# Load semaphores for the first x tile, and the Activation engine's waits on them

A Trainium2 kernel in raw Bass, reviewed for correctness before it was run.

## The reference

~~~python
import math
import jax, jax.numpy as jnp
from jax import lax
import numpy as np
D_MODEL = 1024
BATCH = 1
SEQ = 512
DEPTH = 2
DEC_BATCH = 1
DEC_SEQ = 512
PAST_LEN = 128
N_MIXERS = 2
N_A_LAYERS = (DEPTH + 1) // 2
N_B_LAYERS = DEPTH // 2
HEAD_DIM = 64
DILATION_PAIRS = ((128, 1), (512, 4), (2048, 16))
N_GROUPS_A = len(DILATION_PAIRS)
HEADS_PER_GROUP = 4
N_HEADS_A = N_GROUPS_A * HEADS_PER_GROUP
ATTN_WIDTH = N_HEADS_A * HEAD_DIM
CHUNK = 128
GATE_WIDTH = D_MODEL
N_SPATIAL_GROUPS = 8
SPATIAL_GROUP_WIDTH = GATE_WIDTH // N_SPATIAL_GROUPS
D_FF = 2816
CONV_WIDTH = 3
EPS = 1e-6
NEG_INF = -1e30
kernel_name = 'hybrid_dilated_attn_chunk_gmlp_encoder'
def rmsnorm(x, g):
    xf = x.astype(jnp.float32)
    y = xf * lax.rsqrt(jnp.mean(xf * xf, axis=-1, keepdims=True) + EPS)
    return (y * g.astype(jnp.float32)).astype(x.dtype)
def alibi_slopes(n):
    return jnp.exp2(-8.0 * jnp.arange(1, n + 1, dtype=jnp.float32) / n)
def _dilated_group(q, k, v, r, half, slopes):
    B, S, H, Dh = q.shape
    L = S // r
    blk = half
    nblk = -(-L // blk)
    Lp = nblk * blk
    pad = Lp - L
    def by_residue(t):
        return t.reshape(B, L, r, H, Dh).transpose(0, 2, 1, 3, 4)
    qr, kr, vr = by_residue(q), by_residue(k), by_residue(v)
    qb = jnp.pad(qr, ((0, 0), (0, 0), (0, pad), (0, 0), (0, 0))).reshape(B, r, nblk, blk, H, Dh)
    def windows(t):
        tp = jnp.pad(t, ((0, 0), (0, 0), (blk, pad + blk), (0, 0), (0, 0)))
        parts = [tp[:, :, o * blk:o * blk + Lp].reshape(B, r, nblk, blk, H, Dh) for o in range(3)]
        return jnp.concatenate(parts, axis=3)
    kw, vw = windows(kr), windows(vr)
    s = jnp.einsum('brnihd,brnmhd->brnhim', qb, kw, preferred_element_type=jnp.float32) * (Dh ** -0.5)
    qi = jnp.arange(blk)[:, None]
    km = jnp.arange(3 * blk)[None, :]
    rel = km - blk - qi
    key_pos = jnp.arange(nblk)[:, None] * blk - blk + jnp.arange(3 * blk)[None, :]
    valid = (jnp.abs(rel) <= half)[None] & ((key_pos >= 0) & (key_pos < L))[:, None, :]
    dist = (r * jnp.abs(rel)).astype(jnp.float32)
    s = s - slopes.astype(jnp.float32)[:, None, None] * dist
    s = jnp.where(valid[:, None], s, NEG_INF)
    lse = jax.nn.logsumexp(s, axis=-1)
    p = jnp.exp(s - lse[..., None]).astype(v.dtype)
    o = jnp.einsum('brnhim,brnmhd->brnihd', p, vw)
    o = o.reshape(B, r, Lp, H, Dh)[:, :, :L].transpose(0, 2, 1, 3, 4).reshape(B, S, H, Dh)
    lse = lse.transpose(0, 1, 2, 4, 3).reshape(B, r, Lp, H)[:, :, :L].transpose(0, 2, 1, 3).reshape(B, S, H)
    return o, lse
def dilated_attention_mixer(h, w_qkv, g_q, g_k, w_o):
    B, S, _ = h.shape
    qkv = h @ w_qkv
    q, k, v = jnp.split(qkv, 3, axis=-1)
    q = rmsnorm(q.reshape(B, S, N_HEADS_A, HEAD_DIM), g_q)
    k = rmsnorm(k.reshape(B, S, N_HEADS_A, HEAD_DIM), g_k)
    v = v.reshape(B, S, N_HEADS_A, HEAD_DIM)
    slopes = alibi_slopes(N_HEADS_A)
    outs, lses = [], []
    for g, (w, r) in enumerate(DILATION_PAIRS):
        sl = slice(g * HEADS_PER_GROUP, (g + 1) * HEADS_PER_GROUP)
        o, l = _dilated_group(q[:, :, sl], k[:, :, sl], v[:, :, sl], r, w // (2 * r), slopes[sl])
        outs.append(o)
        lses.append(l)
    alpha = jax.nn.softmax(jnp.stack(lses, axis=0), axis=0)
    o = jnp.concatenate([outs[g] * alpha[g][..., None].astype(outs[g].dtype) for g in range(N_GROUPS_A)], axis=2)
    return o.reshape(B, S, ATTN_WIDTH) @ w_o
def chunk_gmlp_mixer(h, w_in, g_v, w_s, b_s, w_out):
    B, S, _ = h.shape
    z = jax.nn.gelu(h @ w_in)
    u, v = jnp.split(z, 2, axis=-1)
    v = rmsnorm(v, g_v)
    vc = v.reshape(B, S // CHUNK, CHUNK, N_SPATIAL_GROUPS, SPATIAL_GROUP_WIDTH)
    s = jnp.einsum('gpq,bnqgc->bnpgc', w_s, vc) + b_s.T[:, :, None]
    return (u * s.reshape(B, S, GATE_WIDTH)) @ w_out
def conv_gated_ffn(h, w_up, conv_w, conv_b, w_down):
    a = h @ w_up
    C = a.shape[-1]
    a = lax.conv_general_dilated(a, conv_w[:, None, :].astype(a.dtype), window_strides=(1,),
                                 padding=((CONV_WIDTH // 2, CONV_WIDTH // 2),),
                                 dimension_numbers=('NWC', 'WIO', 'NWC'),
                                 feature_group_count=C) + conv_b
    gate, val = jnp.split(a, 2, axis=-1)
    return (jax.nn.silu(gate) * val) @ w_down
def trunk(x, attn_norm_g, attn_w_qkv, attn_q_norm_g, attn_k_norm_g, attn_w_o,
          gmlp_norm_g, gmlp_w_in, gmlp_v_norm_g, gmlp_w_spatial, gmlp_b_spatial, gmlp_w_out,
          ffn_norm_g, ffn_w_up, ffn_conv_w, ffn_conv_b, ffn_w_down):
    for i in range(DEPTH):
        j = i // N_MIXERS
        if i % N_MIXERS == 0:
            x = x + dilated_attention_mixer(rmsnorm(x, attn_norm_g[j]), attn_w_qkv[j],
                                            attn_q_norm_g[j], attn_k_norm_g[j], attn_w_o[j])
        else:
            x = x + chunk_gmlp_mixer(rmsnorm(x, gmlp_norm_g[j]), gmlp_w_in[j], gmlp_v_norm_g[j],
                                     gmlp_w_spatial[j], gmlp_b_spatial[j], gmlp_w_out[j])
        x = x + conv_gated_ffn(rmsnorm(x, ffn_norm_g[i]), ffn_w_up[i], ffn_conv_w[i], ffn_conv_b[i], ffn_w_down[i])
    return x
def setup_inputs(seed: int = 0) -> dict:
    key = jax.random.key(seed)
    ks = jax.random.split(key, 18)
    f32 = jnp.float32
    def nrm(k, shape, scale):
        return jax.random.normal(k, shape, f32) * scale
    def gain(k, shape):
        return 1.0 + 0.02 * jax.random.normal(k, shape, f32)
    return {
        'x_prompt': nrm(ks[0], (BATCH, SEQ, D_MODEL), 1.0),
        'x_sample': nrm(ks[1], (DEC_BATCH, DEC_SEQ, D_MODEL), 1.0),
        'attn_norm_g': gain(ks[2], (N_A_LAYERS, D_MODEL)),
        'attn_w_qkv': nrm(ks[3], (N_A_LAYERS, D_MODEL, 3 * ATTN_WIDTH), D_MODEL ** -0.5),
        'attn_q_norm_g': gain(ks[4], (N_A_LAYERS, HEAD_DIM)),
        'attn_k_norm_g': gain(ks[5], (N_A_LAYERS, HEAD_DIM)),
        'attn_w_o': nrm(ks[6], (N_A_LAYERS, ATTN_WIDTH, D_MODEL), ATTN_WIDTH ** -0.5),
        'gmlp_norm_g': gain(ks[7], (N_B_LAYERS, D_MODEL)),
        'gmlp_w_in': nrm(ks[8], (N_B_LAYERS, D_MODEL, 2 * GATE_WIDTH), D_MODEL ** -0.5),
        'gmlp_v_norm_g': gain(ks[9], (N_B_LAYERS, GATE_WIDTH)),
        'gmlp_w_spatial': nrm(ks[10], (N_B_LAYERS, N_SPATIAL_GROUPS, CHUNK, CHUNK), CHUNK ** -0.5),
        'gmlp_b_spatial': gain(ks[11], (N_B_LAYERS, N_SPATIAL_GROUPS, CHUNK)),
        'gmlp_w_out': nrm(ks[12], (N_B_LAYERS, GATE_WIDTH, D_MODEL), GATE_WIDTH ** -0.5),
        'ffn_norm_g': gain(ks[13], (DEPTH, D_MODEL)),
        'ffn_w_up': nrm(ks[14], (DEPTH, D_MODEL, 2 * D_FF), D_MODEL ** -0.5),
        'ffn_conv_w': nrm(ks[15], (DEPTH, CONV_WIDTH, 2 * D_FF), CONV_WIDTH ** -0.5),
        'ffn_conv_b': nrm(ks[16], (DEPTH, 2 * D_FF), 0.02),
        'ffn_w_down': nrm(ks[17], (DEPTH, D_FF, D_MODEL), D_FF ** -0.5),
    }
def reference(x_prompt, x_sample, attn_norm_g, attn_w_qkv, attn_q_norm_g, attn_k_norm_g, attn_w_o,
              gmlp_norm_g, gmlp_w_in, gmlp_v_norm_g, gmlp_w_spatial, gmlp_b_spatial, gmlp_w_out,
              ffn_norm_g, ffn_w_up, ffn_conv_w, ffn_conv_b, ffn_w_down):
    y_prompt = trunk(x_prompt, attn_norm_g, attn_w_qkv, attn_q_norm_g, attn_k_norm_g, attn_w_o,
                     gmlp_norm_g, gmlp_w_in, gmlp_v_norm_g, gmlp_w_spatial, gmlp_b_spatial, gmlp_w_out,
                     ffn_norm_g, ffn_w_up, ffn_conv_w, ffn_conv_b, ffn_w_down)
    y_sample = trunk(x_sample, attn_norm_g, attn_w_qkv, attn_q_norm_g, attn_k_norm_g, attn_w_o,
                     gmlp_norm_g, gmlp_w_in, gmlp_v_norm_g, gmlp_w_spatial, gmlp_b_spatial, gmlp_w_out,
                     ffn_norm_g, ffn_w_up, ffn_conv_w, ffn_conv_b, ffn_w_down)
    return (y_prompt, y_sample)
_drawn_inputs = setup_inputs
def setup_inputs(seed=0):
    import zlib
    import numpy as np
    out = dict(_drawn_inputs(seed))
    spreads = {}
    factors = {'attn_norm_g': 8.0,
     'attn_q_norm_g': 8.0,
     'attn_k_norm_g': 8.0,
     'gmlp_norm_g': 3.43,
     'gmlp_v_norm_g': 24.827,
     'gmlp_b_spatial': 24.855,
     'ffn_conv_b': 11.968,
     'ffn_norm_g': 8.0}
    for name, (base, spread) in spreads.items():
        noise = np.random.default_rng([zlib.crc32(name.encode()), seed]).standard_normal(out[name].shape)
        drawn = base * np.exp(spread * noise) if base else spread * noise
        out[name] = __import__('jax').numpy.asarray(drawn.astype(out[name].dtype))
    for name, factor in factors.items():
        out[name] = (out[name] * factor).astype(out[name].dtype)
    return out
~~~

## The kernel before

This version failed with a semaphore race:

~~~text
SemaphoreRace: Activation (I-10877) waits for semaphore $113 x_first_ld >= 16, which can be met by SP (I-201) (incremented it to 16) and also by SP (I-202) (incremented it to 32): on hardware the wait may pass after either.
~~~

Parts that the change does not touch are left out, as marked.

~~~python
from contextlib import ExitStack
import concourse.bass as bass
from concourse import mybir
F32 = mybir.dt.float32
F32R = mybir.dt.float32r
ACT = mybir.ActivationFunctionType
ALU = mybir.AluOpType
AX_X = mybir.AxisListType.X
ds = bass.ds
P = 128
D = 1024
S = 512
KD = D // P
NS = 2
HD = 64
AW = 768
KO = AW // P
R = 4
FF = 2816
FT = FF // P
NLAYER = 2
EPS = 1e-6
QK_TILES = 2 * KO
VH = AW // 2
GH = D // 2
NT = S // P
SLOPES = [2.0 ** (-8.0 * (h + 1) / 12) for h in range(12)]
KEYS = S + 2 * P
NUNIT = NS * 4 * R
UP_QK = 0
UP_U = UP_QK + QK_TILES * NS
DN_QKN = 0
DN_WO = DN_QKN + QK_TILES * NS
DN_ST2 = DN_WO + KD * NS
DN_WOUT = DN_ST2 + 4
WT_QK = 0
WT_WO = WT_QK + QK_TILES
WT_U = WT_WO + KD
WT_WOUT = WT_U + KD
P1, P2, P6, P5, P7, P3, P4 = range(7)
A11, A12, A21, A22, S1, S2, S4, S3 = range(8)
WEIGHT = (A11, A12, S2, S1, S3, S4, A22)
OPENS = (True, True, False, True, False, False, False)
NOP = 7
NUP = FT
PLAIN = 3
NWIN = NUP - PLAIN
HALFK = 4
ORDER = tuple((j, q) for j in range(NUP) for q in range(4 if j < PLAIN else NOP))
POS = {jq: n for n, jq in enumerate(ORDER)}
NENT = len(ORDER)
RING = 4
READY = {P1: 4, P5: 5, P2: 9, P6: 10, P3: 11, P7: 12, P4: 13}
NB = 13
NADD = 4 * PLAIN + 3 * NWIN
NSWEEP = 2
NTILE = NSWEEP * FT
GROUPS = tuple((4 * w + m, s) for w in range(NSWEEP) for s in range(NS) for m in range(4))
# ... lines 59 to 61 left out
BANKS = 4
def build(nc, xT, w_qkv, w_o, w_in, w_out, w_up, w_down, wsT, bs, vec, dist, squares, yT):
    with ExitStack() as ctx:
        def sem(name):
            return ctx.enter_context(nc.semaphore(name))
# ... lines 67 to 72 left out
        at = base
        ident, at = place("ident", [P, P], F32, at)
        heads1, at = place("heads1", [P, P], F32, at)
        ones, at = place("ones", [P, P], F32, at)
        heads1_r, at = place("heads1_r", [P, P], F32R, at)
        NV = vec.shape[1]
        v_sb, at = place("vectors", [P, NV], F32, at)
        eps, at = place("eps", [P, 2], F32, at)
        rstd_col, at = place("rstd_col", [P, NS, NT], F32, at)
        vss, at = place("v_sumsq", [P, NS, NT, 2], F32, at)
        vrs, at = place("v_rstd", [P, NS, NT], F32, at)
        smax, at = place("score_max", [P, 3, 4], F32, at)
        at = -(-at // 64) * 64
        rstd, at = place("rstd", [P, NS, S], F32, at)
        sumsq, at = place("sumsq", [P, NS, S], F32, at)
        sq_low, _ = place("sq_low", [P, S], F32R, at)
        sq, at = place("sq", [P, S], F32, at)
        x, at = place("x", [P, KD, NS, S], F32, at)
        act1_at = at
        act1h, at = place("act1h", [P, KD, NS, S], F32R, at)
        act1l, at = place("act1l", [P, KD, NS, S], F32R, at)
        act2_at = at
        act2h, at = place("act2h", [P, KD, NS, S], F32R, at)
        act2l, at = place("act2l", [P, KD, NS, S], F32R, at)
        r_at = at
        KB = 1024
        actP = (act1h, act1l)
        actQ = (act2h, act2l)
        qk, at = place("qk", [P, QK_TILES, NS, S], F32, act2_at)
        vt, at = place("v_tokens", [P, NS, NT, AW], F32, at)
        assert at == r_at + 8 * KB
        w_at = at
        dist_at = w_at + 18 * KB
        qwh, at = place("qwh", [P, 2, KD, P], F32R, w_at)
        qwl, at = place("qwl", [P, 2, KD, P], F32R, at)
        qws, at = place("qws", [P, 2, KD, P], F32, at)
        assert at == w_at + 24 * KB
        sq_high, at = place("sq_high", [P, S], F32R, at)
        assert at <= nc.sbuf_usable_end
        vwh, at = place("vwh", [P, 4, VH], F32R, act2_at)
        vwl, at = place("vwl", [P, 4, VH], F32R, at)
        vws, at = place("vws", [P, 4, VH], F32, at)
        xsq, _ = place("xsq", [P, 4, NS, S], F32, act2_at + QK_TILES * NS * S * 4)
        v_diag, _ = place("v_diagonals", [P, NS, NT, P], F32, w_at + 8 * KB)
        dist_sb, _ = place("dist_sb", [P, 9, P], F32, dist_at)
        owh, at = place("owh", [P, 2, KO, P], F32R, w_at)
        owl, at = place("owl", [P, 2, KO, P], F32R, at)
        ows, at = place("ows", [P, 2, KO, P], F32, at)
        tail1 = act1_at + KO * NS * S * 4
        z_sb, _ = place("z", [P, 2, KEYS], F32, tail1)
        z2_sb = rstd[:].rearrange("p s n -> p (s n)")[:, 0:KEYS]
        z_first = [place(f"z_first{q}", [P, KEYS], F32, w_at + 8 * q * KB)[0] for q in range(2)]
        xsum, _ = place("xsum", [P, 2, S], F32, tail1)
        pT, _ = place("pT", [P, 2, KEYS], F32, tail1 + KD * NS * S * 4)
        ffn_mem = []
        for layer, u_at, d_at in ((0, act2_at, act1_at), (1, act1_at, act2_at)):
            n = f"{layer}"
            raw = [place("raw0" + n, [P, 4, HALFK, P], F32, r_at + 26 * KB)[0],
                   place("raw1" + n, [P, 4, HALFK, P], F32, d_at + 56 * KB)[0]]
            spl_at = (0, 4, 8, 12) if layer == 0 else (16, 20, 0, 4)
            spl = [place(f"spl{n}{q}", [P, 2, HALFK, P], F32R, r_at + a * KB)[0] for q, a in enumerate(spl_at)]
            sums, _ = place("sums" + n, [P, 4, HALFK, P], F32, r_at + (16 if layer == 0 else 8) * KB)
            b_at = {P1: d_at, P2: d_at + 16 * KB, P5: d_at + 32 * KB, P6: u_at, P7: u_at + 16 * KB,
                    P3: u_at + 32 * KB, P4: u_at + 48 * KB}
            bh = [place(f"bh{n}{q}", [P, HALFK, S], F32R, b_at[q])[0] for q in range(NOP)]
            bl = [place(f"bl{n}{q}", [P, HALFK, S], F32R, b_at[q] + 8 * KB)[0] for q in range(NOP)]
            yg, _ = place("gate_out" + n, [P, NS, S], F32, d_at + 48 * KB)
            hb, _ = place("hidden" + n, [P, NS, S], F32, d_at + 52 * KB)
            dg, _ = place("diagonals" + n, [P, NS, NT, P], F32, d_at + 40 * KB)
            tile = []
            for q in range(4):
                hh, at = place(f"hid_h{n}{q}", [P, NS, S], F32R, d_at + q * 12 * KB)
                hw, _ = place(f"hid_w{n}{q}", [P, NS, S], F32, at)
                hl, at = place(f"hid_l{n}{q}", [P, NS, S], F32R, at)
                wh, at = place(f"down_h{n}{q}", [P, S], F32R, at)
                ww, _ = place(f"down_w{n}{q}", [P, S], F32, at)
                wl, at = place(f"down_l{n}{q}", [P, S], F32R, at)
                tile.append(dict(hh=hh, hw=hw, hl=hl, wh=wh, ww=ww, wl=wl))
            ffn_mem.append(dict(raw=raw, spl=spl, sums=sums, bh=bh, bl=bl, yg=yg, hb=hb, dg=dg, tile=tile))
        t1, u2 = rstd[:, 0], rstd[:, 1]
        hidden = nc.dram_tensor("hidden_kept", (NLAYER, FT, P, NS, S), F32).ap()
        x_kept = nc.dram_tensor("x_kept", (NLAYER, KD, P, NS * S), F32).ap()
        u_sb, at = place("u", [P, KD, NS, S], F32, act1_at)
        gv_sb, at = place("gv_tokens", [P, NS, NT, D], F32, at)
        gw, at = place("gw", [P, 4, 2, GH], F32R, r_at)
        gwh, gwl = gw[:, :, 0], gw[:, :, 1]
        u_first_ld = [place(f"u_first_ld{q}", [P, KD, P], F32, act1_at + (2 + 3 * q) * NS * S * 4)[0]
                      for q in range(2)]
        u_first = [place(f"u_first{q}", [P, 2, KD, P], F32R, act1_at + (3 + 3 * q) * NS * S * 4)[0]
                   for q in range(2)]
        squares2 = ffn_mem[0]["yg"]
        mwh, at = place("mwh", [P, 2, KD, P], F32R, r_at)
        mwl, at = place("mwl", [P, 2, KD, P], F32R, at)
        ws_sb, at = place("ws_sb", [P, KD, P], F32, r_at + 18 * KB)
        bs_sb, at = place("bs_sb", [P, KD, P], F32, at)
        gws, _ = place("gws", [P, 4, GH], F32, at)
        mws, at = place("mws", [P, 2, KD, P], F32, at)
        assert at <= nc.sbuf_usable_end
        bank = ctx.enter_context(nc.psum_tensor("bank", [P, 8, S], F32))
        bank_flat = bank[:].rearrange("p b n -> p (b n)")
        G_ATTN, G_GMLP, G_FFN, G_V, G_QK = 0, 8, 16, 32, 40
        CW, CB = 52, 52 + NLAYER * 3 * 2 * FT
        def col(c):
            return v_sb[:, ds(c, 1)]
        const_ld = sem("const_ld")
        taps_ld = sem("taps_ld")
        mat_ld = sem("mat_ld")
        dist_ld = sem("dist_ld")
        gml_ld = sem("gml_ld")
        x_ld = [sem(f"x_ld{k}") for k in range(KD)]
        x_first_ld = sem("x_first_ld")
        x_first_hi = sem("x_first_hi")
        x_first_lo = sem("x_first_lo")
        eps_set = sem("eps_set")
        up_mm = sem("up_mm")
        up_ev = sem("up_ev")
        dn_mm = sem("dn_mm")
        dn_ev = sem("dn_ev")
        qk_ld = [sem(f"qk_ld{q}") for q in range(2)]
        wt_ld = [sem(f"wt_ld{q}") for q in range(2)]
        wt_hi = sem("wt_hi")
        wt_split = sem("wt_split")
        vs_ld = [sem(f"vs_ld{q}") for q in range(4)]
        vs_hi = sem("vs_hi")
        vs_split = sem("vs_split")
        vs_used = sem("vs_used")
        v_mm = sem("v_mm")
        v_ev = sem("v_ev")
        raw_ld = [sem(f"raw_ld{q}") for q in range(2)]
        w_sum = sem("w_sum")
        sp_hi = sem("sp_hi")
        sp_lo = sem("sp_lo")
        prod = sem("prod")
        st_col = sem("st_col")
        st_root = sem("st_root")
        st_rec = sem("st_rec")
        st_diag = sem("st_diag")
        st_row = sem("st_row")
        st_copy = sem("st_copy")
        b_gain = sem("b_gain")
        b_norm = sem("b_norm")
        b_norm12 = sem("b_norm12")
        b_t = sem("b_t")
        b_hi = sem("b_hi")
        b_lo = sem("b_lo")
        cp_t1 = sem("cp_t1")
        cp_u2 = sem("cp_u2")
        cp_p5 = sem("cp_p5")
        c_add = sem("c_add")
        h_st = [sem(f"h_st{s}") for s in range(NS)]
        d_ld = [sem(f"d_ld{q}") for q in range(4)]
        d_hi = sem("d_hi")
        d_lo = sem("d_lo")
        d_used = sem("d_used")
        d_mm = sem("d_mm")
        x_add = sem("x_add")
        x_out = sem("x_out")
        x_back = sem("x_back")
        xg_hi = sem("xg_hi")
        xg_lo = sem("xg_lo")
        x_nat = sem("x_nat")
        sq_done = sem("sq_done")
        sq_add = sem("sq_add")
        v_stat = sem("v_stat")
        v_root = sem("v_root")
        v_rec = sem("v_rec")
        v_dg = sem("v_dg")
        v_row = sem("v_row")
        table_ld = sem("table_ld")
        st_sqrt = sem("st_sqrt")
        heads_set = sem("heads_set")
        qn_raw = sem("qn_raw")
        qn_high = sem("qn_high")
        qn_sq = sem("qn_sq")
        qn_sqrt = sem("qn_sqrt")
        qn_rec = sem("qn_rec")
        qn_half = sem("qn_half")
        s_mm = sem("s_mm")
        z_seg = sem("z_seg")
        z_max = sem("z_max")
        z_nmax = sem("z_nmax")
        z_exp = sem("z_exp")
        z_rec = sem("z_rec")
        z_done = sem("z_done")
        t_mm = sem("t_mm")
        t_ev = sem("t_ev")
        pv_mm = sem("pv_mm")
        o_hi = sem("o_hi")
        o_lo = sem("o_lo")
        cv_mid = sem("cv_mid")
        cv_left = sem("cv_left")
        cv_done = sem("cv_done")
        silu = sem("silu")
        hid = sem("hid")
        u_gelu = sem("u_gelu")
        vv_ss = sem("vv_ss")
        vv_sum = sem("vv_sum")
        vv_sqrt = sem("vv_sqrt")
        vv_rec = sem("vv_rec")
        vv_done = sem("vv_done")
        y_f = sem("y_f")
        y_hi = sem("y_hi")
        y_lo = sem("y_lo")
        stored = sem("stored")
        block = ctx.enter_context(nc.Block())
        def u_group(t):
            return UP_U + (4 * t - 2 if t else 0)
        def gate_group(t):
            return UP_U + (4 * t + 4 if t < KD - 1 else 4 * KD - 2)
        def wout_group(r):
            return (r % 2, r // 2) if r < 4 else (r // 2, r % 2)
        def z_buf(n):
            if n < 2:
                return z_first[n][:]
            return z_sb[:, n % 3] if n % 3 < 2 else z2_sb
        def banks(j):
            z = j % 2
            return 5 * z, 5 * z + 1, 5 * z + 2, 3 + z
        def raw_landed(layer, j):
            return 32 * (layer * NUP // 2 + j // 2 + 1)
        NPASS = 4
        NSLAB = NPASS * KD
        NSLAB_V = 2 * KD
        V_ORDER = ((0, 0), (1, 1), (2, 2), (3, 3), (4, None), (5, 4), (6, None), (7, 5), (None, 6), (None, 7))
        @block.sync
        def _(sp):
            w_qk = w_qkv.rearrange("(k p) n -> p k n", p=P)
            w_o_v = w_o.rearrange("(k p) n -> p k n", p=P)
            w_in_v = w_in.rearrange("(k p) n -> p k n", p=P)
            w_out_v = w_out.rearrange("(k p) n -> p k n", p=P)
            def slabs(stage, w, c0, width, n0, halves, others):
                for sl in range(len(halves) * KD):
                    half, k = halves[sl // KD], sl % KD
                    if sl >= 4:
                        sp.wait_ge(vs_split, n0 + sl - 3)
                    sp.dma_start(stage[:, sl % 4], w[:, k, c0 + half * width:c0 + (half + 1) * width]) \
                        .then_inc(vs_ld[sl % 4], 16)
                    others(sl)
            def with_v_slab(sl):
                if sl == 0:
                    sp.dma_start(x[:, 0, 0, 0:P], xT[0, :, 0, 0:P]).then_inc(x_first_ld, 16)
                    sp.dma_start(x[:, 0, 0, P:S], xT[0, :, 0, P:S]).then_inc(x_first_ld, 16)
                    sp.dma_start(x[:, 0, 1], xT[0, :, 1]).then_inc(x_ld[0], 16)
                for k in {1: (1,), 2: (2,), 3: (3, 4, 5, 6, 7)}.get(sl, ()):
                    sp.dma_start(x[:, k], xT[k]).then_inc(x_ld[k], 16)
                if sl == 3:
                    for i, m in enumerate((ident, heads1, ones)):
                        sp.dma_start(m[:], squares[i]).then_inc(mat_ld, 16)
                if sl == 8:
                    qk_load(0)
                    qk_load(1)
            def qk_load(t):
                for h in range(2):
                    to = (h if t % 3 == 0 else 1 - h) * HD
                    c = t * P + h * HD
                    sp.dma_start(qws[:, t % 2, :, to:to + HD], w_qk[:, :, c:c + HD]).then_inc(qk_ld[t % 2], 16)
            slabs(vws, w_qk, 2 * AW, VH, 0, (0, 1), with_v_slab)
            for t in range(2, QK_TILES):
                sp.wait_ge(wt_split, t - 1)
                qk_load(t)
            sp.wait_ge(wt_split, QK_TILES)
            sp.dma_start(dist_sb[:], dist).then_inc(dist_ld, 16)
            sp.wait_ge(up_mm, UP_U)
            for q in range(2):
                sp.dma_start(ows[:, q], w_o_v[:, :, q * P:(q + 1) * P]).then_inc(wt_ld[q], 16)
            with sp.Fori(0, KD // 2 - 1) as j:
                for q in range(2):
                    sp.wait_ge(wt_split, j * 2 + (WT_WO + q + 1))
                    sp.dma_start(ows[:, q], w_o_v[:, :, ds(j * (2 * P) + (2 + q) * P, P)]).then_inc(wt_ld[q], 16)
            def raw_load(layer, j):
                wu = w_up[layer].rearrange("(k p) n -> p k n", p=P)
                if j >= 2:
                    sp.wait_ge(sp_lo, layer * NENT + POS[j - 2, A22 if j - 2 < PLAIN else P4] + 1)
                for m in range(2):
                    c = m * FF + j * P
                    sp.dma_start(ffn_mem[layer]["raw"][j % 2][:, 2 * m:2 * m + 2].rearrange("p q k n -> p (q k) n"),
                                 wu[:, :, c:c + P]).then_inc(raw_ld[j % 2], 16)
            def store(layer, j):
                for s in (1, 0):
                    sp.wait_ge(hid, (layer * NUP + j) * 2 + 2 - s)
                    sp.dma_start(hidden[layer, j, :, s], ffn_mem[layer]["hb"][:, s]).then_inc(h_st[s], 16)
            def tile_used(eng, layer, n):
                w, k = n // FT, n % FT
                if k == FT - 1:
                    eng.wait_ge(d_mm, layer * len(GROUPS) + 8 * w + 8)
                else:
                    eng.wait_ge(d_used, (layer * NSWEEP + w) * (FT - 1) + k + 1)
            def tile_load(layer, n):
                w, k = n // FT, n % FT
                if n >= 4:
                    tile_used(sp, layer, n - 4)
                else:
                    sp.wait_ge(prod, layer * NENT + POS[NUP - 1, (P1, P2, P5, P5)[n]] + 1)
                for s in range(NS):
                    sp.wait_ge(h_st[s], 16 * (layer * NUP + k + 1))
                m = ffn_mem[layer]["tile"][n % 4]
                sp.dma_start(m["hw"][:], hidden[layer, k]).then_inc(d_ld[n % 4], 16)
                sp.dma_start(m["ww"][:], w_down[layer, k * P:(k + 1) * P, w * S:(w + 1) * S]) \
                    .then_inc(d_ld[n % 4], 16)
            def ffn_loads(layer):
                raw_load(layer, 0)
                for m in range(KD):
                    if layer == 0:
                        sp.wait_ge(x_nat, 2 * m + 2)
                    else:
                        sp.wait_ge(dn_ev, BANKS + DN_WOUT + (4 if m < 2 else 2 * m + 2))
                    sp.dma_start(x_kept[layer, m], x[:, m].rearrange("p s n -> p (s n)")).then_inc(x_out, 16)
                    if m == 0 and layer == 0:
                        sp.wait_ge(pv_mm, NUNIT)
                        raw_load(layer, 1)
                if layer == 1:
                    sp.wait_ge(dn_mm, DN_WOUT + KD * NS)
                    raw_load(layer, 1)
                for j in range(NUP):
                    if j == NUP - 1:
                        tile_load(layer, 0)
                        tile_load(layer, 1)
                    if j:
                        store(layer, j - 1)
                    if j + 2 < NUP:
                        raw_load(layer, j + 2)
                    if j == PLAIN + 2:
                        sp.wait_ge(b_lo, NB * (layer + 1))
                        for m in range(KD):
                            sp.dma_start(x[:, m].rearrange("p s n -> p (s n)"), x_kept[layer, m]).then_inc(x_back, 16)
                tile_load(layer, 2)
                tile_load(layer, 3)
                store(layer, NUP - 1)
                for n in range(4, NTILE):
                    tile_load(layer, n)
            sp.wait_ge(z_seg, 3 * NUNIT)
            ffn_loads(0)
            def with_gv_slab(sl):
                if sl != 7:
                    return
                tile_used(sp, 0, NTILE - 1)
                for q in range(2):
                    sp.dma_start(u_first_ld[q][:], w_in_v[:, :, q * P:(q + 1) * P]).then_inc(wt_ld[q], 16)
                sp.dma_start(ws_sb[:], wsT).then_inc(gml_ld, 16)
                sp.dma_start(bs_sb[:], bs).then_inc(gml_ld, 16)
            sp.wait_ge(sp_lo, NENT)
            slabs(gws, w_in_v, D, GH, NSLAB_V, (0, 0, 1, 1), with_gv_slab)
            sp.wait_ge(vs_split, NSLAB_V + NSLAB)
            for t in range(2, 2 * KD):
                sp.wait_ge(wt_split, WT_U + t - 1)
                w, c = (w_in_v, t) if t < KD else (w_out_v, t - KD)
                sp.dma_start(mws[:, t % 2], w[:, :, c * P:(c + 1) * P]).then_inc(wt_ld[t % 2], 16)
            sp.wait_ge(wt_split, WT_WOUT + KD)
            ffn_loads(1)
            for i, (m, s) in enumerate(GROUPS):
                sp.wait_ge(x_add, len(GROUPS) + i + 1)
                sp.dma_start(yT[m, :, s], x[:, m, s]).then_inc(stored, 16)
# ... lines 425 to 711 left out
            def down_tile(layer, n, groups):
                w, k, m = n // FT, n % FT, ffn_mem[layer]["tile"][n % 4]
                h0, x0 = layer * NUP, layer * len(GROUPS)
                pe.wait_ge(d_lo, (layer * NTILE + n) * 2 + 2)
                for g in groups:
                    i, s = g % 4, g // 4
                    if n == 0 and i == 0:
                        pe.wait_ge(hid, (h0 + NUP - 1 + s) * 2)
                        pe.wait_ge(cv_done, (h0 + NUP - 1 + s) * 4)
                    if n == FT:
                        pe.wait_ge(x_add, x0 + g + 1)
                    last = triple(bank[:, g], m["wh"][:, i * P:(i + 1) * P], m["wl"][:, i * P:(i + 1) * P],
                                  m["hh"][:, s], m["hl"][:, s], k == 0, k == FT - 1)
                    if k == FT - 1:
                        last.then_inc(d_mm, 1)
                if k < FT - 1 and groups[-1] == 7:
                    last.then_inc(d_used, 1)
            def ffn(layer, act, xg0, adds):
                for j in range(PLAIN):
                    plain_job(layer, j, act, xg0, adds)
                for j in range(PLAIN, NUP):
                    for o in range(NOP):
                        product(layer, j, o)
                for half in range(NS):
                    for n in range(3):
                        down_tile(layer, n, range(4 * half, 4 * half + 4))
                for n in range(3, NTILE):
                    down_tile(layer, n, range(8))
            ffn(0, actQ, KD, SQ_1 + 16)
            pe.wait_ge(up_ev, BANKS + UP_U)
            def gm_stats(k):
                if k in (3, 4):
                    s = k - 3
                    if s == 0:
                        pe.wait_ge(x_add, len(GROUPS))
                    stats(DN_ST2 + 2 * s, s, SQ_2 + 12 + 4 * s, True)
            gv_tokens(gm_stats)
            pe.wait_ge(v_ev, 2 * NPASS * NT - NT)
            def u_tile(t):
                pe.wait_ge(wt_split, WT_U + t + 1)
                wh, wl = (mwh[:, t % 2], mwl[:, t % 2]) if t >= 2 else (u_first[t][:, 0], u_first[t][:, 1])
                for s in range(NS):
                    up_group(u_group(t) + s, (u_group(t) + s) % 4, wh, wl, actQ, s)
            def gate(t):
                for s in range(NS):
                    n = gate_group(t) + s
                    if t == 0:
                        pe.wait_ge(vv_done, NT * (s + 1))
                    pe.wait_ge(up_ev, n + 1)
                    for c in range(NT):
                        last = mm(bank[:, n % 4, c * P:(c + 1) * P], gv_sb[:, s, c, t * P:(t + 1) * P],
                                  ws_sb[:, t], start=True, stop=True)
                    last.then_inc(up_mm, 1)
            u_tile(0)
            pe.wait_ge(gml_ld, 32)
            for t in range(1, KD):
                u_tile(t)
                gate(t - 1)
            gate(KD - 1)
            pe.wait_ge(v_ev, 2 * NPASS * NT)
            for r in range(KD * NS):
                m, s = wout_group(r)
                n = DN_WOUT + r
                pe.wait_ge(wt_split, WT_WOUT + m + 1)
                pe.wait_ge(dn_ev, n + 1)
                for k in range(KD):
                    if m == 0:
                        pe.wait_ge(y_lo, s * KD + k + 1)
                    last = passes(bank[:, 4 + n % 4], mwh[:, m % 2, k], mwl[:, m % 2, k],
                                  act2h[:, k, s], act2l[:, k, s], k == 0, k == KD - 1)
                last.then_inc(dn_mm, 1)
            ffn(1, actP, KD + 32, SQ_3 + 16)
        def slab_wait(eng, sl, n0):
            if sl < 4:
                return
            p, k = (sl - 4) // KD, (sl - 4) % KD
            if n0:
                used, mms, per = 2 * (KD - 1), NS * 2 * NT, NT
            else:
                used, mms, per = 0, 0, NS * NT
            if k == KD - 1:
                eng.wait_ge(v_mm, mms + (p + 1) * per)
            else:
                eng.wait_ge(vs_used, used + p * (KD - 1) + k + 1)
        @block.scalar
        def _(act):
            A = nc.scalar.activation
            def value(v):
                return v if isinstance(v, int) else act.snap(act.to_reg(v))
            def ring_hi(tile, stage, wh, used=None, q=None):
                q = tile % 2 if q is None else q
                if tile < QK_TILES:
                    act.wait_ge(qk_ld[q], (tile // 2) * 32 + 32)
                else:
                    act.wait_ge(wt_ld[q], ((tile - QK_TILES) // 2) * 16 + 16)
                if used is not None:
                    act.wait_ge(used[0], used[1])
                A(wh[:, q], stage[:, q], ACT.Copy).then_inc(wt_hi, 1)
            act.dma_start(v_sb[:, 0:CW], vec[:, 0:CW]).then_inc(const_ld, 16)
            act.dma_start(v_sb[:, CW:NV], vec[:, CW:NV]).then_inc(taps_ld, 16)
            act.wait_ge(eps_set, 1)
            A(rstd_col[:, 0, 0:1], eps[:, 0:1], ACT.Copy).then_inc(table_ld, 1)
            act.wait_ge(const_ld, 16)
            def slab_hi(sl, stage, wh, n0):
                act.wait_ge(vs_ld[sl % 4], 16 * ((n0 + sl) // 4 + 1))
                slab_wait(act, sl, n0)
                A(wh[:, sl % 4], stage[:, sl % 4], ACT.Copy).then_inc(vs_hi, 1)
            def x_hi(k):
                if k == 0:
                    for i, c in enumerate((slice(0, P), slice(P, S))):
                        act.wait_ge(x_first_ld, 16 * i + 16)
                        A(act1h[:, 0, 0, c], x[:, 0, 0, c], ACT.Copy, scale=col(G_ATTN)).then_inc(x_first_hi, 1)
                    act.wait_ge(x_ld[0], 16)
                    A(act1h[:, 0, 1], x[:, 0, 1], ACT.Copy, scale=col(G_ATTN)).then_inc(xg_hi, 1)
                else:
                    act.wait_ge(x_ld[k], 16)
                    A(act1h[:, k], x[:, k], ACT.Copy, scale=col(G_ATTN + k)).then_inc(xg_hi, 1)
            for k, sl in V_ORDER:
                if sl is not None:
                    slab_hi(sl, vws, vwh, 0)
                if k is not None:
                    x_hi(k)
                    if k >= 4:
                        act.wait_ge(sq_add, k - 3)
                    A(xsq[:, k % 4], x[:, k], ACT.Square).then_inc(sq_done, 1)
            act.wait_ge(v_stat, 1)
            act.wait_ge(table_ld, 1)
            A(rstd_col[:].rearrange("p s c -> p (s c)"), bank[:, NS * NT - 1, VH:VH + NS * NT], ACT.Sqrt,
              scale=1.0 / D, bias=eps[:, 0:1]).then_inc(v_root, 1)
            def root(n, width):
                act.wait_ge(dn_mm, n + 1)
                b = bank[:, 4 + n % 4, 0:width]
                A(b, b, ACT.Sqrt, scale=1.0 / D, bias=eps[:, 0:1]).then_inc(st_sqrt, 1)
            def v_out(h, b):
                s, c = b // NT, b % NT
                if b == 0 and h == 0:
                    act.wait_ge(v_rec, 1)
                act.wait_ge(v_mm, NS * NT * h + b + 1)
                A(vt[:, s, c, h * VH:(h + 1) * VH], bank[:, b, 0:VH], ACT.Copy, scale=rstd_col[:, s, c:c + 1]) \
                    .then_inc(v_ev, 1)
                if h == 0:
                    A(rstd[:, s, c * P:(c + 1) * P], bank[:, b, VH:S], ACT.Copy).then_inc(v_row, 1)
            def token_ev(p, dst, width, func):
                half, s = p // 2, p % 2
                for c in range(NT):
                    act.wait_ge(v_mm, NS * 2 * NT + p * NT + c + 1)
                    A(dst[:, s, c, half * width:(half + 1) * width], bank[:, 4 * s + c, 0:width], func,
                      scale=rstd_col[:, s, c:c + 1]).then_inc(v_ev, 1)
            for sl in range(KD, NSLAB_V):
                if sl == KD + 4:
                    for q in range(2):
                        ring_hi(q, qws, qwh)
                slab_hi(sl, vws, vwh, 0)
                if sl == KD + 2:
                    for b in range(NS * NT):
                        v_out(0, b)
            for b in range(NS * NT):
                v_out(1, b)
            def qk_step(n0, r, split, sqrt):
                if sqrt:
                    qk_sqrt(n0 + (r - 1), (r - 1) % 4)
                act.wait_ge(up_ev, n0 + (BANKS + r + 1))
                A(sq[:], sumsq[:, r % 2], ACT.Square).then_inc(qn_raw, 1)
                act.wait_ge(qn_raw, n0 + (r + 1))
                A(sq_high[:], sq[:], ACT.Copy).then_inc(qn_high, 1)
                if split and r % 2 == 1:
                    q = r // 2
                    act.wait_ge(qk_ld[q], n0 * 8 + 64)
                    act.wait_ge(up_mm, n0 + (r + 1))
                    A(qwh[:, q], qws[:, q], ACT.Copy).then_inc(wt_hi, 1)
            def qk_sqrt(n, r):
                act.wait_ge(dn_mm, n + (DN_QKN + 1))
                b = bank[:, 4 + (DN_QKN + r) % 4]
                A(b, b, ACT.Sqrt, scale=1.0 / HD, bias=eps[:, 0:1]).then_inc(qn_sqrt, 1)
            act.wait_ge(mat_ld, 16 * 3)
            A(heads1_r[:], heads1[:], ACT.Copy).then_inc(heads_set, 1)
            for r in range(4):
                qk_step(0, r, True, r > 0)
            with act.Fori(1, QK_TILES // 2 - 1) as j:
                for r in range(4):
                    qk_step(j * 4, r, True, True)
            for r in range(2):
                qk_step(QK_TILES * NS - 4, r, False, True)
            def normed(n):
                act.wait_ge(z_rec, n + 1)
                z = z_buf(n)
                A(z, z, ACT.Copy, scale=smax[:, n % 3, 3:4]).then_inc(z_done, 1)
            for n in range(NUNIT + 3):
                u = n - 2
                if 0 <= u < NUNIT:
                    act.wait_ge(t_mm, u + 1)
                    if u >= 2:
                        act.wait_ge(pv_mm, u - 1)
                    A(pT[:, u % 2], bank_flat[:, 2 * S:2 * S + KEYS], ACT.Copy).then_inc(t_ev, 1)
                if 1 <= n <= NUNIT:
                    normed(n - 1)
                if n < NUNIT:
                    act.wait_ge(z_nmax, n + 1)
                    z = z_buf(n)
                    A(z, z, ACT.Exp, scale=HD ** -0.5, bias=smax[:, n % 3, 1:2],
                      accum_out=smax[:, n % 3, 2:3]).then_inc(z_exp, 1)
                if n in (0, 1, 2):
                    qk_sqrt(QK_TILES * NS - 3 + n, n + 1)
                if n in (0, 1):
                    act.wait_ge(up_ev, BANKS + UP_U - 1 + n)
                    A(sq[:], sumsq[:, n], ACT.Square).then_inc(qn_raw, 1)
                    act.wait_ge(qn_raw, QK_TILES * NS - 1 + n)
                    A(sq_high[:], sq[:], ACT.Copy).then_inc(qn_high, 1)
                if n in (8, 9):
                    if n == 8:
                        act.wait_ge(up_mm, UP_U)
                    ring_hi(WT_WO + n - 8, ows, owh)
                u = n - 3
                if u >= 0 and u % R == R - 1:
                    s, j = u // (4 * R), (u // R) % 4
                    pair = (u // R) % 2
                    rows = slice(HD * (j % 2), HD * (j % 2) + HD)
                    act.wait_ge(pv_mm, u + 1)
                    A(act1h[:, j, s], bank[:, 4 + 2 * pair], ACT.Copy).then_inc(o_hi, 1)
                    A(act1h[rows, 4 + j // 2, s], bank[rows, 5 + 2 * pair], ACT.Copy).then_inc(o_hi, 1)
            def wo_body(j, split):
# ... lines 933 to 1206 left out
        def _(dve):
            V = nc.vector
# ... lines 1209 to 1666 left out
        def _(pool):
            G = nc.gpsimd
# ... lines 1669 to 1726 left out
def kernel(x_prompt, x_sample, attn_norm_g, attn_w_qkv, attn_q_norm_g, attn_k_norm_g, attn_w_o,
# ... lines 1728 to 1734 left out
    xs = np.stack([np.asarray(x_prompt)[0], np.asarray(x_sample)[0]])
    xT = c(xs.reshape(NS, S // R, R, KD, P).transpose(3, 4, 0, 2, 1).reshape(KD, P, NS, S))
    def cols(a):
        return np.asarray(a).reshape(-1, P).T
    gq = np.tile(np.asarray(attn_q_norm_g)[0], 2)[:, None]
    gk = np.tile(np.asarray(attn_k_norm_g)[0], 2)[:, None]
# ... lines 1741 to 1762 left out
    arrays = dict(
        xT=xT, w_qkv=wqkv, w_o=wo, w_in=c(np.asarray(gmlp_w_in)[0]),
        w_out=c(np.asarray(gmlp_w_out)[0]), w_up=c(np.asarray(ffn_w_up)), w_down=c(np.asarray(ffn_w_down)),
        wsT=wsT, bs=bs, vec=vec, dist=dist, squares=squares)
    nc = bacc.Bacc("TRN2", target_bir_lowering=False, num_devices=1)
    args = {n: nc.dram_tensor(n, a.shape, F32, kind="ExternalInput").ap() for n, a in arrays.items()}
    yT = nc.dram_tensor("yT", (KD, P, NS, S), F32, kind="ExternalOutput").ap()
# ... lines 1770 to 1774 left out
~~~

## The change

The first x tile of sequence 0 is loaded in two pieces, columns 0:P and P:S, so that the Activation engine can start rounding the first 128 tokens before the rest has landed. Each piece now gets its own load semaphore. Activation waits for the semaphore of the piece it is about to read. Data, layout, issue order and the downstream counters `x_first_hi`, `x_first_lo`, `xg_hi` and `xg_lo` stay as they were.

~~~diff
--- before.py
+++ after.py
@@ -179,9 +179,9 @@
         mat_ld = sem("mat_ld")
         dist_ld = sem("dist_ld")
         gml_ld = sem("gml_ld")
         x_ld = [sem(f"x_ld{k}") for k in range(KD)]
-        x_first_ld = sem("x_first_ld")
+        x_first_ld = [sem(f"x_first_ld{q}") for q in range(2)]
         x_first_hi = sem("x_first_hi")
         x_first_lo = sem("x_first_lo")
         eps_set = sem("eps_set")
         up_mm = sem("up_mm")
@@ -309,10 +309,10 @@
                         .then_inc(vs_ld[sl % 4], 16)
                     others(sl)
             def with_v_slab(sl):
                 if sl == 0:
-                    sp.dma_start(x[:, 0, 0, 0:P], xT[0, :, 0, 0:P]).then_inc(x_first_ld, 16)
-                    sp.dma_start(x[:, 0, 0, P:S], xT[0, :, 0, P:S]).then_inc(x_first_ld, 16)
+                    sp.dma_start(x[:, 0, 0, 0:P], xT[0, :, 0, 0:P]).then_inc(x_first_ld[0], 16)
+                    sp.dma_start(x[:, 0, 0, P:S], xT[0, :, 0, P:S]).then_inc(x_first_ld[1], 16)
                     sp.dma_start(x[:, 0, 1], xT[0, :, 1]).then_inc(x_ld[0], 16)
                 for k in {1: (1,), 2: (2,), 3: (3, 4, 5, 6, 7)}.get(sl, ()):
                     sp.dma_start(x[:, k], xT[k]).then_inc(x_ld[k], 16)
                 if sl == 3:
@@ -818,9 +818,9 @@
                 A(wh[:, sl % 4], stage[:, sl % 4], ACT.Copy).then_inc(vs_hi, 1)
             def x_hi(k):
                 if k == 0:
                     for i, c in enumerate((slice(0, P), slice(P, S))):
-                        act.wait_ge(x_first_ld, 16 * i + 16)
+                        act.wait_ge(x_first_ld[i], 16)
                         A(act1h[:, 0, 0, c], x[:, 0, 0, c], ACT.Copy, scale=col(G_ATTN)).then_inc(x_first_hi, 1)
                     act.wait_ge(x_ld[0], 16)
                     A(act1h[:, 0, 1], x[:, 0, 1], ACT.Copy, scale=col(G_ATTN)).then_inc(xg_hi, 1)
                 else:
~~~

## The check

The check is the build for the chip, then a run in the instruction-level simulator with its race detector on. The run must end, and the outputs must be finite and agree with the reference within bounds. The ways it can end:

A. it passes
B. a data race: two accesses to the same memory (SBUF, PSUM or DRAM) that nothing orders, a PSUM bank conflict among them
C. a semaphore race: a wait that different increments can meet, or an increment or clear that is not ordered with a wait and can change what the wait sees
D. deadlock or hang: instructions wait on each other for ever, whether the build finds the cycle, the simulator stops, or the run times out
E. NaN or inf turns up in an output or on the way
F. wrong values: finite, but they differ from the reference by more than the check allows
G. a read of memory that was never written or still holds another tile's data, or an access out of bounds
H. the build refuses the kernel: no space, an operand or instruction that the hardware rules do not allow, or a check of the builder such as low-precision accumulation
I. the chip stops the program with an error

## The review, before the run

**The reported race.** Before the change, two SP DMAs added 16 each to one semaphore, and Activation waited for 16 and then 32. The Trainium skill's "DMA: Bandwidth & Descriptors" explains the danger. A DMA's 16 is the sum of partial completions, so two DMAs in flight on one semaphore can fill each other's count, and DMAs from one queue are not ordered.

Now `x[:, 0, 0, 0:P]` increments only `x_first_ld[0]`, and `x[:, 0, 0, P:S]` only `x_first_ld[1]`. Each DMA is issued once, at `sl == 0` of the only `slabs` call that passes `with_v_slab`. Each semaphore therefore goes 0 to 16 once, and `act.wait_ge(x_first_ld[i], 16)` has one possible setter.

**Index match.** In `enumerate((slice(0, P), slice(P, S)))`, i = 0 reads 0:P and waits on element 0, and i = 1 reads P:S and waits on element 1. The DMA destinations match. The s = 1 half is still ordered by `x_ld[0]`, which has one DMA and one wait of 16.

**Other readers of x[:, 0].** `A(xsq[:, k % 4], x[:, k], ACT.Square)` follows `x_hi(0)` on the same engine, after all three load waits. The low-half producer is in an omitted part. Ordered by `x_first_hi` or `xg_hi`, it inherits the load through Activation's wait. A leftover scalar use of `x_first_ld` would fail now that the name is a list. The diff shows one allocation, two increments and one wait, and none of the other parts shown uses it.

**Counts.** `x_first_hi` still gets two increments from one in-order engine, and `xg_hi` one per k, eight in all from `x_hi`. The change moves neither.

**Deadlock.** Both DMAs are issued without a wait in front of them, right after slab 0. Activation's `slab_hi(0, ...)` needs only `vs_ld[0]`. No cycle is added.

**Semaphore budget.** About 118 named semaphores are now allocated. The old `x_first_ld` was the fourteenth and was number $113, so the list begins near $100 and ends near $217. That is below 256.

**The same pattern elsewhere.**
- `vs_ld[sl % 4]`: from `sl >= 4` on a slot reloads only after `vs_split` shows its last slab consumed, and the first four `gws` loads stand behind `sp_lo >= NENT` instead, so one load per semaphore is in flight.
- `qk_ld`: two DMAs, and the wait is for the full 32. The next pair is gated by `wt_split`.
- `wt_ld`: one DMA per trip, and each reload waits for the earlier split, except the `u_first_ld` loads, which stand behind `sp_lo >= NENT` instead.
- `mat_ld` waits for 48 from three DMAs, and `gml_ld` for 32 from two. Both are full totals.
- `raw_ld`: `raw_landed` counts 32 per job. Reuse waits on `sp_lo` for job j-2.
- `h_st[s]`: `hb` is one buffer, so store j+1 should be chained behind store j through `hid`. The guard that waits before overwriting `hb` is in an omitted part.
- `const_ld` and `taps_ld` are already separate.

**Buffers.** The two x DMAs write disjoint columns of a region placed on its own. `dist_sb` overlays `qws` after `wt_split >= QK_TILES`. `ows` overlays `qwl` and `qws` after `up_mm >= UP_U`. `raw0` of layer 0 overlays `dist_sb` and `sq_high` after `z_seg >= 3 * NUNIT`. `z_first` is dead before `owh` is written at n = 8, since `t_mm >= 7` has passed by then. None of these moves with the change.

**Numerics and shapes.** The copies, scales and operand ranges are identical, and element sizes and alignment are unchanged. No uninitialised read is introduced: all of x[:, 0, 0] is covered by 0:P and P:S.

**Least trusted place.** The consumers of `x_first_hi` and `x_first_lo` on the tensor and vector engines are in omitted parts. The earlier run stopped at the load wait, so their waits for the two pieces may not have been exercised. A missing wait on the second piece would be a data race. Nothing visible suggests one.

Chances: A 79%, B 7%, C 5%, D 2%, E 1%, F 3%, G 1%, H 1%, I 1%.

Forecast: A.

## The result

The version passed the check. It also gave the right result on a Trainium2 chip.

## Why

The earlier try decides the main point. With both pieces on one semaphore, the race detector reported that Activation's wait for `x_first_ld >= 16` could be met by SP's I-201 and also by I-202. The only difference now is one semaphore per piece, and the check passes. The shared counter was therefore the fault, and no second one stood behind it for this check to find.

**The wait.** SP issues `sp.dma_start(x[:, 0, 0, 0:P], xT[0, :, 0, 0:P]).then_inc(x_first_ld[0], 16)`, and the P:S piece increments `x_first_ld[1]`. Both sit under `if sl == 0:`, and only the `slabs(vws, ...)` call passes `with_v_slab`, so each is issued once. Each semaphore goes from 0 to 16 once. Activation's `act.wait_ge(x_first_ld[i], 16)` asks for the whole total of one DMA, and no other increment shown can help to meet it.

In the old form, 16 was a partial total of 32 with both DMAs possibly in flight. The Trainium skill's "DMA: Bandwidth & Descriptors" says that a DMA's engines finish independently and that two DMAs in flight on one semaphore can fill each other's count. Issue order on the SP queue does not repair that.

**The pairing.** `enumerate((slice(0, P), slice(P, S)))` gives i = 0 to 0:P and i = 1 to P:S, the same pairing as on the loads. With the two swapped, each wait would still have one setter. The copy of 0:P would then wait only for the semaphore of the P:S load, not for that of its own load (not run).

**The count.** Each element now receives only 16. Had the old expression `16 * i + 16` been kept with the new list, the second wait would ask for 32 of a semaphore that stops at 16, and Activation would never go on (not run).

**The other half of the tile.** `x_ld[0]` counts only `x[:, 0, 1]`. `A(xsq[:, k % 4], x[:, k], ACT.Square)` reads both sequences. Its read is ordered behind the loads because it follows `x_hi(0)` in Activation's program, after all three waits.

**Progress.** The loads follow slab 0, for which `sl >= 4` is false, so nothing on SP holds them back. Activation first needs `const_ld`, `eps_set` and `vs_ld[0]`, and nothing shown makes any of these depend on the x pieces.

**Shared semaphores that remain.** `mat_ld` takes three DMAs and is waited at 48, `gml_ld` two and 32, and each `qk_ld` pair ends at a multiple of 32. These waits name the total of everything issued so far, and the next load into a `qk_ld` slot is held by `wt_split`. They pass, so sharing is not the fault in itself; a wait at a partial total of DMAs that may be in flight together is.

**Budget.** The visible list has 118 semaphores. The old `x_first_ld` was the fourteenth at $113, so one more stays below 256 if the numbers are consecutive.

The evidence does not settle whether the old version ever gave wrong data on a chip, since no chip run of it is shown. It does not show what the early start on the first 128 tokens gains in time. How the other engines order their reads of the two pieces lies in omitted parts; only the pass speaks for them.

## On a chip

A simulator pass leaves open whether the real timing of DMA completion exposes an ordering that the detector does not model; here a Trainium2 run also gave the right result, though one right run does not prove ordering by itself. That DMA engines finish independently, so that only the full 16 means the data has landed, rests on the skill page "DMA: Bandwidth & Descriptors"; that each wait has one setter rests on the code.

## The review in hindsight

The forecast was right. The step that decided it was "Each semaphore therefore goes 0 to 16 once, and `act.wait_ge(x_first_ld[i], 16)` has one possible setter", followed by matching index to slice on both sides. That closes the reported race and also rules out trading it for a data race or a hang at Activation's two copies.

One real gap is in the section on the same pattern elsewhere. It does not list `d_ld`, which takes two DMAs per slot, or `x_out`, `x_back` and `stored`, each of which takes many DMAs on a single semaphore. Their increments are printed, and they too put several DMAs on one semaphore; no wait for them is printed. They should have been named as open and were passed over. The place named as least trusted, the consumers of `x_first_hi` and `x_first_lo`, raised no fault in the check, though their code is not shown.

## What to carry to other kernels

When one load is split so that a consumer can start on the first piece, give each piece its own semaphore, because a wait at a partial total of two DMAs in flight can be met by either, or by parts of both. Where a semaphore stays shared, check that each wait names the total of all DMAs issued on it up to some point, that the next one is held back until those have landed, and that a buffer is loaded again only once its data is consumed. After such a split, check the new pairing three ways: each increment against its destination slice, each wait against the slice it guards, and each wait value against the most its semaphore can reach.
